# A change to a kernel

A Trainium2 kernel in raw Bass. Each change is traced through the code before it is run; then its result is given, and at the end why.

## The inputs

From the reference program:

~~~python
D_MODEL = 1024
BATCH = 1
SEQ = 1024
DEPTH = 1
MIX_WIDTH = D_MODEL
SB_HEADS = 8
SB_HEAD_DIM = 64
SB_WIDTH = SB_HEADS * SB_HEAD_DIM
SB_SCALE = SB_HEAD_DIM ** -0.5
MLA_HEADS = 4
QK_NOPE = 128
QK_ROPE = 64
V_DIM = 128
Q_LORA = 256
KV_LORA = 128
MLA_WIDTH = MLA_HEADS * V_DIM
MLA_SCALE = (QK_NOPE + QK_ROPE) ** -0.5
ROPE_BASE = 10000.0
IN_COLS = 3 * SB_WIDTH + Q_LORA + KV_LORA + QK_ROPE
D_FF = 4 * D_MODEL
BLOCK_Q = 128
NORM_EPS = 1e-6
_first_inputs = first_inputs
_narrow_inputs = first_inputs
DEPTH_2 = 2
BLOCK = 128
HEAD_DIM = 64
N_HEADS_FOX = 16
N_HEADS_DIL = 16
WIDTH_FOX = N_HEADS_FOX * HEAD_DIM
WIDTH_DIL = N_HEADS_DIL * HEAD_DIM
DIL_PATTERNS = ((128, 1), (512, 4), (2048, 16))
N_HEADS_RET = 4
RET_QK_DIM = 256
RET_V_DIM = 512
RET_CHUNK = 128
ROT_BASE = 10000.0
EPS = 1e-6
NEG = -1e30
N_EVEN = (DEPTH_2 + 1) // 2
N_ODD = DEPTH_2 // 2
EVEN_IN = 4 * WIDTH_FOX + N_HEADS_FOX + 4 * WIDTH_DIL
EVEN_MIX = WIDTH_FOX + WIDTH_DIL
f32 = jnp.float32
def setup_inputs(seed=0):
    out = dict(first_inputs(seed))
    for name, value in second_inputs(seed + 1).items():
        if name != "x":
            out[name + "_2"] = value
    return out
def setup_inputs(seed=0):
    import zlib
    import numpy as np
    out = dict(_drawn_inputs(seed))
    spreads = {}
    factors = {'even_norm_2': 8.0, 'even_b_f_2': 3.947, 'odd_norm_2': 64.0, 'final_norm_2': 7.38}
    for name, (base, spread) in spreads.items():
        noise = np.random.default_rng([zlib.crc32(name.encode()), seed]).standard_normal(out[name].shape)
        drawn = base * np.exp(spread * noise) if base else spread * noise
        out[name] = __import__('jax').numpy.asarray(drawn.astype(out[name].dtype))
    for name, factor in factors.items():
        out[name] = (out[name] * factor).astype(out[name].dtype)
    return out
~~~

## The kernel

This version passes the check below. Parts that the changes do not touch are left out, as marked.

~~~python
from contextlib import ExitStack
import numpy as np
import concourse.bass as bass
from concourse import mybir
ALU = mybir.AluOpType
ACT = mybir.ActivationFunctionType
F32 = mybir.dt.float32
FR = mybir.dt.float32r
BF16 = mybir.dt.bfloat16
I32 = mybir.dt.int32
P = 128
SEQ = 1024
D = 1024
KT = D // P
TT = SEQ // P
# ... lines 16 to 20 left out
MLA_HEADS, NOPE, ROPE, V_DIM = 4, 128, 64, 128
Q_LORA, KV_LORA = 256, 128
MLA_SCALE = (NOPE + ROPE) ** -0.5
LATENT_COLS = 2 * MLA_HEADS * (NOPE + ROPE) + MLA_HEADS * (NOPE + V_DIM)
# ... lines 25 to 30 left out
RET_HEADS, RET_QK, RET_V = 4, 256, 512
# ... lines 32 to 39 left out
        self.sem = sem
        self.base = 0
    def at(self, v):
        return v + self.base
# ... lines 44 to 65 left out
def program(nc, x, positions, attn_norm_g, w_in, q_a_norm_g, w_q_b, kv_a_norm_g, w_kv_b, sb_out_norm_g,
# ... lines 67 to 83 left out
    stored = sem("stored")
    squares = sem("squares")
    squares_dve = sem("squares_dve")
    mean_sq = sem("mean_sq")
# ... lines 88 to 90 left out
    normed = sem("normed")
# ... lines 92 to 94 left out
    w_raw = [sem(f"w_raw{i}") for i in range(5)]
    w_go = sem("w_go")
    w_hi = sem("w_hi")
    w_lo = sem("w_lo")
    w_used = sem("w_used")
    dense_done = sem("dense_done")
# ... lines 101 to 152 left out
    UH = sb0("u_hi", [P, KT, SEQ], FR)
    UL = sb0("u_lo", [P, KT, SEQ], FR)
# ... lines 155 to 196 left out
    def rstd_chain_act(act, v, ln, r):
        act.wait_ge(mean_sq.sem, mean_sq.at(1))
# ... lines 199 to 201 left out
    def rstd_chain_dve(dve, v, r, q):
        dve.wait_ge(root.sem, root.at(1))
        dve.wait_ge(mean_sq.sem, mean_sq.at(1))
# ... lines 205 to 217 left out
    def norm_stage(stage, segments, src=None, resident=None, dest=None, in_place=False, hi=None, lo=None, save=None,
# ... lines 219 to 222 left out
        W = sum(w for _, w, _ in segments)
# ... lines 224 to 238 left out
        with block:
            @block.sync
            def _(sp):
# ... lines 242 to 252 left out
                if save is not None:
                    sp.dma_start(save.rearrange("(t p) d -> p t d", p=P), xt[:]).then_inc(stored.sem, 16)
                    sp.wait_ge(stored.sem, stored.at(16))
                if dest is not None:
                    to = dest.rearrange("(t p) d -> p t d", p=P)
                    for t in range(TT):
                        sp.wait_ge(normed.sem, normed.at(t + 1))
# ... lines 260 to 272 left out
            def _(act):
# ... lines 274 to 282 left out
                if turning:
                    for t in range(TT):
                        for g in range(ng):
                            n = ng * t + g
                            act.wait_ge(turned.sem, turned.at(n + 1))
                            nc.scalar.activation(hi[place(t, g)], banks(n), ACT.Copy).then_inc(hi_done.sem, 1)
            @block.vector
            def _(dve):
# ... lines 291 to 304 left out
                last.then_inc(mean_sq.sem, 1)
                rstd_chain_dve(dve, v, r, q)
                dve.wait_ge(gain_in.sem, gain_in.at(16 * ns))
                def scale(t):
# ... lines 309 to 315 left out
                    last.then_inc(normed.sem, 1)
# ... lines 317 to 321 left out
                for t in range(TT):
                    if turning:
                        for g in range(ng):
                            n = ng * t + g
                            dve.wait_ge(hi_done.sem, hi_done.at(n + 1))
                            nc.vector.tensor_tensor(lo[place(t, g)], banks(n), hi[place(t, g)].bitcast(F32),
                                                    ALU.subtract).then_inc(lo_done.sem, 1)
# ... lines 329 to 331 left out
            def _(pe):
                if ahead is not None:
                    w_open_pe(pe, ahead[0], opening)
                if turning:
                    for t in range(TT):
                        pe.wait_ge(normed.sem, normed.at(t + 1))
# ... lines 338 to 349 left out
        if save is not None:
            stored.close(16)
# ... lines 352 to 354 left out
        normed.close(TT)
# ... lines 356 to 363 left out
    def turn_norm_stage(stage, segments, hi, lo, src=None, resident=None, save=None, ahead=None, opening=True,
                        beside=None, diagonal=None, pre=None):
# ... lines 366 to 368 left out
        W = sum(w for _, w, _ in segments)
        NK = W // P
# ... lines 371 to 373 left out
        gain_rows = sb("gain_rows", [NK, P])
        gains = sb("gains", [P, NK])
        junk = sb("junk", [P, W])
        junk_dve = sb("junk_dve", [P, W])
        phases = 1 if pre is None else 2
        stat = sb("stat", [P, 2 * phases, 5, ns, GT_])
        scaled = sb("scaled", [P, TT, ns, P]) if diagonal is None else diagonal
        pre_gains = None if pre is None else sb("pre_gains", [P, W])
        LAST = 2 * (phases - 1)
# ... lines 383 to 388 left out
        def place(n):
            g, k = divmod(n, NK)
            return (slice(None), k, slice(g * HALF, g * HALF + HALF))
        block = nc.Block()
        with block:
            @block.sync
            def _(sp):
# ... lines 396 to 398 left out
                if pre is not None:
                    sp.dma_start(pre_gains[:], pre.partition_broadcast(P)).then_inc(table_in.sem, 16)
# ... lines 401 to 409 left out
                if save is not None:
                    if pre is not None:
                        sp.wait_ge(rescaled.sem, rescaled.at(TT))
                    sp.dma_start(save.rearrange("(t p) d -> p t d", p=P), xt[:]).then_inc(stored.sem, 16)
                    sp.wait_ge(stored.sem, stored.at(16))
            @block.gpsimd
            def _(pool):
# ... lines 417 to 423 stand in the diff
                    beside(pool)
            @block.scalar
            def _(act):
# ... lines 427 to 437 left out
                def chain(j):
                    ss, v, ln, r, q = group_stat(j)
                    act.wait_ge(mean_sq.sem, mean_sq.at(j + 1))
                    nc.scalar.activation(ln, v, ACT.Ln).then_inc(ln_done.sem, 1)
                    act.wait_ge(ln_done.sem, ln_done.at(j + 1))
                    nc.scalar.activation(r, ln, ACT.Exp, scale=-0.5).then_inc(root.sem, 1)
                def squared_again(t):
                    ss, v, ln, r, q = group_stat(2 + t // GT_)
                    act.wait_ge(rescaled.sem, rescaled.at(t + 1))
                    act.wait_ge(squares.sem, squares.at(TT // 2 * ns + t))
                    nc.scalar.activation(junk[:], xt[:, t, :], ACT.Square, accum_out=ss[:, 0, t % GT_:t % GT_ + 1])\
                        .then_inc(squares.sem, 1)
                squared(0)
                chain(0)
                act.wait_ge(gain_turned.sem, gain_turned.at(1))
                nc.scalar.activation(gains[:], bank(7)[:, 0:NK], ACT.Copy).then_inc(gain_out.sem, 1)
                squared(1)
                act.wait_ge(gain_out.sem, gain_out.at(1))
                if pre is not None:
                    chain(1)
                    for t in range(GT_):
                        squared_again(t)
# ... lines 460 to 471 stand in the diff
            @block.vector
            def _(dve):
                def squared(g):
# ... lines 475 to 489 left out
                def mean(j):
# ... lines 491 to 493 left out
                    last.then_inc(mean_sq.sem, 1)
# ... lines 495 to 497 left out
                def chain(j):
                    ss, v, ln, r, q = group_stat(j)
                    dve.wait_ge(root.sem, root.at(j + 1))
                    dve.wait_ge(mean_sq.sem, mean_sq.at(j + 1))
                    nc.vector.tensor_tensor(q, r, r, ALU.mult).then_inc(newton.sem, 1)
                    dve.wait_ge(newton.sem, newton.at(4 * j + 1))
                    nc.vector.tensor_tensor(q, q, v, ALU.mult).then_inc(newton.sem, 1)
                    dve.wait_ge(newton.sem, newton.at(4 * j + 2))
                    nc.vector.tensor_scalar(q, q, -0.5, 1.5, ALU.mult, ALU.add).then_inc(newton.sem, 1)
                    dve.wait_ge(newton.sem, newton.at(4 * j + 3))
                    nc.vector.tensor_tensor(r, r, q, ALU.mult).then_inc(newton.sem, 1)
                    dve.wait_ge(newton.sem, newton.at(4 * j + 4))
                def diagonals(g):
                    ss, v, ln, r, q = group_stat(LAST + g)
                    for i, t in enumerate(GROUPS[g]):
# ... lines 513 to 515 left out
                        last.then_inc(normed.sem, 1)
# ... lines 517 to 521 left out
                def lo_of(n):
                    k = n % NK
                    dve.wait_ge(hi_done.sem, hi_done.at(n + 1))
                    nc.vector.scalar_tensor_tensor(out=lo[place(n)], in0=bank(n), scalar=gains[:, k:k + 1],
                                                   in1=hi[place(n)].bitcast(F32), op0=ALU.mult, op1=ALU.subtract)\
                        .then_inc(lo_done.sem, 1)
                squared(0)
                chain(0)
                if pre is None:
                    diagonals(0)
                squared(1)
                if pre is not None:
# ... lines 534 to 536 left out
                    chain(1)
# ... lines 538 to 540 left out
                    chain(2)
                    diagonals(0)
                    rescale(6)
                    rescale(7)
                dve.wait_ge(gain_out.sem, gain_out.at(1))
# ... lines 546 to 552 stand in the diff
            @block.tensor
            def _(pe):
                if ahead is not None:
                    w_open_pe(pe, ahead[0], opening)
                pe.wait_ge(gain_in.sem, gain_in.at(16 * ns))
                nc.tensor.transpose(bank(7)[:, 0:NK], gain_rows[:], ident[0:NK, 0:NK]).then_inc(gain_turned.sem, 1)
                pe.wait_ge(gain_out.sem, gain_out.at(1))
                for n in range(2 * NK):
                    g, k = divmod(n, NK)
                    if n >= 8:
                        pe.wait_ge(lo_done.sem, lo_done.at(n - 7))
                    for i, t in enumerate(GROUPS[g]):
                        if k == 0:
                            if src is not None:
                                pe.wait_ge(tile_in[t // 2].sem, tile_in[t // 2].at(16))
                            pe.wait_ge(normed.sem, normed.at(t + 1))
# ... lines 569 to 577 left out
        if save is not None:
            stored.close(16)
        squares.close(TT // 2 * ns + (TT if pre is not None else 0))
        squares_dve.close(TT // 2 * ns)
        if pre is not None:
            table_in.close(16)
            rescaled.close(TT)
        for m in (mean_sq, ln_done, root):
            m.close(2 * phases)
        newton.close(8 * phases)
        normed.close(TT)
        for m in (turned, hi_done, lo_done):
            m.close(2 * NK)
# ... lines 591 to 597 left out
    class Weights:
        def __init__(self, sb, slots, base=None):
            old = base.slots if base else 0
            self.slots = slots
            raw = sb("w_raw", [P, slots - old, SEQ])
            hi = sb("w_hi", [P, slots - old, SEQ], FR)
            lo = sb("w_lo", [P, slots - old, SEQ], FR)
            self.raw, self.hi, self.lo = (Slots((parts.parts if base else []) + [t[:, s, :] for s in range(slots - old)])
                                          for parts, t in zip((base.raw, base.hi, base.lo) if base else (0, 0, 0),
                                                              (raw, hi, lo)))
    def w_load(sp, w, it, per, u, parts):
        sp.wait_ge(w_lo.sem, w_lo.at(it * per + u + 1))
        for dst, src in parts(w.raw[:, u % w.slots, :]):
            sp.dma_start(dst, src).then_inc(w_raw[u % w.slots].sem, 16)
    def w_open_pool(pool, w):
        pool.sem_inc(w_lo.sem, w.slots)
    def w_open_pe(pe, w, opening=True):
        pe.sem_inc(w_used.sem, w.slots - (1 if opening else 0))
    def w_split(pool, w, it, per, u, loads=1, fresh=False):
        s = u % w.slots
        uses = per // w.slots
        pool.wait_ge(w_raw[s].sem, w_raw[s].at((it * uses + u // w.slots + 1) * 16 * loads))
        if not fresh:
            pool.wait_ge(w_used.sem, w_used.at(it * per + u + 1))
        pool.sem_inc(w_go.sem, 1)
        nc.gpsimd.tensor_copy(w.hi[:, s, :], w.raw[:, s, :]).then_inc(w_hi.sem, 1)
        pool.wait_ge(w_hi.sem, w_hi.at(it * per + u + 1))
        nc.gpsimd.tensor_tensor(w.lo[:, s, :], w.raw[:, s, :], w.hi[:, s, :].bitcast(F32),
                                ALU.subtract).then_inc(w_lo.sem, 1)
    def w_arrived(pe, w, it, per, u):
        pe.wait_ge(w_lo.sem, w_lo.at(it * per + u + 1 + w.slots))
    def w_close(w, rounds, per, opening=True):
        w_lo.close(rounds * per + w.slots)
        w_used.close(rounds * per + w.slots - (1 if opening else 0))
        w_hi.close(rounds * per)
        for s in range(w.slots):
            w_raw[s].close(rounds * (per // w.slots) * 16)
# ... lines 635 to 708 left out
    def stick_stage(stage, rounds, weight, bases, w):
        ctx = ExitStack()
        sb = allocator(ctx, stage)
        per = 3
        ND = 2 * per
        KN, QN, VN = (sb(name, [P, SEQ]) for name in ("k_next", "q_next", "v_next"))
# ... lines 715 to 742 left out
        def index(long, c):
            if long:
                return 2 * c - 1 if c else 0
            return 2 * c + 2 if c + 1 < NCY else 2 * NCY - 1
# ... lines 747 to 771 left out
        with block:
# ... lines 773 to 912 left out
            def _(act):
                def take_half(p, n, src):
# ... lines 915 to 922 left out
                    act.wait_ge(dense_done.sem, dense_done.at(ND * p + n + 1))
                    nc.scalar.activation(NEXT[u][:, half * HALF:(half + 1) * HALF], src, ACT.Copy,
                                         scale=SB_DIM ** -0.5 if u == 1 else 1.0).then_inc(dense_out.sem, 1)
                def split_of(p, hh, i):
# ... lines 927 to 930 left out
                    act.wait_ge(dense_out.sem, dense_out.at(ND * p + 2 + 2 * i))
# ... lines 932 to 944 left out
                def probs(long, c):
                    if c >= 2:
                        act.wait_ge(probs_turned.sem, probs_turned.at(3 * (c - 2) + (2 if long else 3)))
                    act.wait_ge(scores_taken.sem, scores_taken.at(index(long, c) + 1))
# ... lines 949 to 956 left out
                def rows_out(c):
                    hh, p, at = head_of(c), pair_of(c), 4 * (c % 4 // 2)
                    act.wait_ge(av_done.sem, av_done.at(3 * c + 3))
                    if c % CYCLES == 1:
                        act.wait_ge(stored.sem, stored.at(32 * p))
# ... lines 962 to 964 left out
                def store(p):
                    act.wait_ge(head_out.sem, head_out.at(4 * p + 4))
                    to = OM.rearrange("(t p) d -> p t d", p=P)[:, :, p * P:(p + 1) * P]
                    act.dma_start(to[:, 2:TT, :], Y[:, 0:TT - 2, :]).then_inc(stored.sem, 16)
                    act.dma_start(to[:, 0:2, :], Y[:, TT - 2:TT, :]).then_inc(stored.sem, 16)
# ... lines 970 to 1007 left out
                act.wait_ge(stored.sem, stored.at(32 * rounds))
            @block.vector
            def _(dve):
# ... lines 1011 to 1020 left out
                def later(long, c):
# ... lines 1022 to 1028 left out
                    if before >= 0:
                        dve.wait_ge(probs_ready.sem, probs_ready.at(index(long, before) + 1))
# ... lines 1031 to 1033 left out
                    nc.vector.tensor_tensor(r, S, r, ALU.subtract).then_inc(scores_taken.sem, 1)
# ... lines 1035 to 1057 left out
        w_hi.close(rounds * per)
        for m in w_raw[:per]:
            m.close(16 * rounds)
        step_pool.close(2)
        dense_done.close(ND * rounds)
        dense_out.close(ND * rounds)
# ... lines 1064 to 1075 left out
        stored.close(32 * rounds)
        ctx.close()
    def even_stage(stage, kinds, rounds, weight, bases, b_f, w, after):
        ctx = ExitStack()
        sb = allocator(ctx, stage)
        per = 4
        total = rounds * len(kinds)
        starts = [i * rounds for i in range(len(kinds))]
        QN, KN, VN, GN = (sb(name, [P, SEQ]) for name in ("q_next", "k_next", "v_next", "g_next"))
        NEXT = (QN, KN, VN, GN)
# ... lines 1086 to 1114 left out
        ND = 8
# ... lines 1116 to 1141 left out
        SPLIT_ACT = {first[1] + 7: (0, 0), first[2]: (0, 1), first[2] + 2: (0, 2),
                     first[3] + 5: (1, 0), first[3] + 6: (1, 1), first[3] + 7: (1, 2)}
        SPLIT_DVE = {first[2]: (0, 0), first[2] + 2: (0, 1), first[3] + 6: (1, 0), first[3] + 7: (1, 1)}
        GATE_ACT = {first[1] + 4: 0, first[1] + 5: 1, first[1] + 6: 2, first[2] + 3: 3}
# ... lines 1146 to 1151 stand in the diff
        with block:
            @block.sync
            def _(sp):
                for dst, src in cols(weight, 4 * WIDTH)(f_raw):
                    sp.dma_start(dst, src).then_inc(w_raw[4].sem, 16)
# ... lines 1157 to 1163 left out
                sp.wait_ge(w_lo.sem, w_lo.at(total * per + w.slots))
                for u in range(w.slots):
                    for dst, src in after(0, u)(w.raw[:, u, :]):
                        sp.dma_start(dst, src).then_inc(w_raw[u].sem, 16)
                sp.wait_ge(split_hi.sem, split_hi.at(6 * total))
                sp.wait_ge(split_lo.sem, split_lo.at(4 * total))
                for m in y_stored:
                    sp.wait_ge(m.sem, m.at(16 * rounds))
                rows_load(sp, (QN[:], KN[:]))
            def each_pair(engine, body, straight=False):
                n = len(kinds)
                body(kinds[0], kinds[0], 0, 2)
                for i, (kind, start) in enumerate(zip(kinds, starts)):
# ... lines 1177 to 1183 left out
                    for left in range(peeled, 0, -1):
                        pair = start + rounds - left
                        nxt = kind if left > 1 else kinds[i + 1] if i + 1 < n else None
                        body(kind, nxt, pair, min(total - 1 - pair, 2))
            @block.gpsimd
            def _(pool):
# ... lines 1190 to 1193 left out
                def split(pair, u):
                    s = u % w.slots
                    pool.wait_ge(w_raw[s].sem, w_raw[s].at((pair * 2 + u // 2 + 1) * 16))
                    pool.wait_ge(dense_done.sem, dense_done.at(ND * pair + 2 * u - 2))
                    pool.sem_inc(w_go.sem, 1)
                    nc.gpsimd.tensor_copy(w.hi[:, s, :], w.raw[:, s, :]).then_inc(w_hi.sem, 1)
                    pool.wait_ge(w_hi.sem, w_hi.at(pair * per + u + 1))
                    nc.gpsimd.tensor_tensor(w.lo[:, s, :], w.raw[:, s, :], w.hi[:, s, :].bitcast(F32),
                                            ALU.subtract).then_inc(w_lo.sem, 1)
                def normal(pair, g, i):
                    s = HALF_TILES * g + i
                    at = slice(offs[g % 2][i], offs[g % 2][i] + widths[g % 2][i])
                    pool.wait_ge(inverse_ready.sem, inverse_ready.at(NS * pair + s + 1))
# ... lines 1207 to 1213 stand in the diff
                        elif g == GROUPS - 1 and left >= 2:
                            split(it + 2, 0)
                        if g < GROUPS - 1 or nxt:
                            for i in range(HALF_TILES):
                                normal(it if g < GROUPS - 1 else it + 1, (g + 1) % GROUPS, i)
                        if g == 0:
                            pool.wait_ge(v_out_dve.sem, v_out_dve.at(2 * it + 2))
# ... lines 1221 to 1226 stand in the diff
                pool.wait_ge(w_raw[4].sem, w_raw[4].at(16))
                pool.sem_inc(w_go.sem, 1)
                nc.gpsimd.tensor_copy(f_hi, f_raw.rearrange("p (b c) -> p b c", c=HALF)).then_inc(forget_w.sem, 1)
                pool.wait_ge(forget_w.sem, forget_w.at(1))
                nc.gpsimd.tensor_tensor(f_lo, f_raw.rearrange("p (b c) -> p b c", c=HALF), f_hi.bitcast(F32),
                                        ALU.subtract).then_inc(forget_w.sem, 1)
                pool.wait_ge(forget_w.sem, forget_w.at(2))
                split(0, 2)
                split(0, 3)
                for i in range(HALF_TILES):
# ... lines 1237 to 1250 stand in the diff
                    return not (isinstance(pair, int) and NS * pair + s < 2)
                def eighth(pair, e, dst):
                    n, piece = e // 4, e % 4
# ... lines 1254 to 1260 left out
                    if piece == 3:
                        last.then_inc(dense_done.sem, 1)
                def turn_v(pair, g, bank):
                    if g == 0:
                        pe.wait_ge(dense_out.sem, dense_out.at(ND * pair + 6))
# ... lines 1266 to 1269 left out
                def scores(kind, pair, g, i, more):
# ... lines 1271 to 1277 left out
                    if qt in (4, 5) and hh == 0:
                        pe.wait_ge(dense_out.sem, dense_out.at(ND * pair + {4: 6, 5: 7}[qt]))
                        if qt == 4:
                            pe.wait_ge(v_out_dve.sem, v_out_dve.at(2 * pair + 2))
                    if qt in (4, 5) and hh == 1 and more:
                        pe.wait_ge(dense_out.sem, dense_out.at(ND * (pair + 1) + {4: 2, 5: 3}[qt]))
# ... lines 1284 to 1321 left out
                def attend(kind, nxt, it, left):
                    for n in range(NP):
# ... lines 1324 to 1336 left out
                        for e in eighths_at(n) if nxt else ():
                            half = e // 4
                            if e % 4 == 0:
                                if HALF_BANK[half] == 7:
                                    before = {0: 0, 3: 1, 4: 4, 7: 5}[half]
                                    pe.wait_ge(dense_out.sem, dense_out.at(ND * (it + 1) + before))
# ... lines 1343 to 1350 left out
                def forget():
                    pe.wait_ge(forget_w.sem, forget_w.at(2))
                    hi, lo = (f.rearrange("p b c -> p (b c)") for f in (f_hi, f_lo))
# ... lines 1354 to 1369 left out
                pe.wait_ge(dense_out.sem, dense_out.at(ND))
# ... lines 1371 to 1376 left out
            def _(act):
                act.dma_start(dilated[:], tables["dilated"]).then_inc(gain_in.sem, 16)
                def take_half(pair, n, bank):
                    u, half = n // 2, n % 2
                    act.wait_ge(dense_done.sem, dense_done.at(ND * pair + n + 1))
# ... lines 1382 to 1405 left out
                def gate(pair, i):
                    if i == 0:
                        act.wait_ge(dense_out.sem, dense_out.at(ND * pair + ND))
# ... lines 1409 to 1448 left out
                def attend(kind, nxt, it, left):
                    for n in range(NP):
# ... lines 1451 to 1471 left out
                        if n in SPLIT_ACT and nxt:
# ... lines 1473 to 1475 left out
                            elif i == 1:
                                act.wait_ge(dense_out.sem, dense_out.at(ND * (it + 1) + 4))
# ... lines 1478 to 1484 left out
                        if nxt == "fox" and n in (first[2], first[3] + 2):
                            hh = 0 if n == first[2] else 1
                            act.wait_ge(scores_taken.sem, scores_taken.at(NS * it + TT * (hh + 1)))
# ... lines 1488 to 1495 stand in the diff
                    part_out(it, GROUPS - 1)
                for n in range(4):
                    take_half(0, n, n % 4)
                for hh in range(2):
# ... lines 1500 to 1513 left out
                act.dma_start(NC, f_sum).then_inc(stored.sem, 16)
# ... lines 1515 to 1518 left out
                act.wait_ge(stored.sem, stored.at(16))
# ... lines 1520 to 1524 left out
                store(total, 1)
            @block.vector
            def _(dve):
                def gate(pair, i):
                    if i == 0:
                        dve.wait_ge(gate_exp.sem, gate_exp.at(4 * pair + 3))
                        nc.vector.scalar_tensor_tensor(out=GE[:], in0=GN[:], scalar=0.0, in1=GE[:], op0=ALU.min,
                                                       op1=ALU.subtract).then_inc(gate_step.sem, 1)
# ... lines 1533 to 1535 left out
                def split_of(pair, hh, i):
                    m, o = main(hh), main(1 - hh)
                    if i == 0:
                        dve.wait_ge(split_hi.sem, split_hi.at(6 * pair + 3 * hh + 1))
                        ins = nc.vector.tensor_tensor(QHL[o, hh, :], QN[m, :], QHL[m, hh, :].bitcast(F32),
                                                      ALU.subtract)
                    else:
                        dve.wait_ge(split_hi.sem, split_hi.at(6 * pair + 3 * hh + 2))
                        ins = nc.vector.tensor_tensor(KLO[m, hh, :], KN[m, :], KHH[m, hh, :].bitcast(F32),
                                                      ALU.subtract)
                    ins.then_inc(split_lo.sem, 1)
                def v_lo(pair, g, bank):
# ... lines 1548 to 1550 left out
                    nc.vector.tensor_tensor(VS[:, 0, at, SB_DIM:P], rows[:, :, 0:SB_DIM],
                                            VS[:, 0, at, 0:SB_DIM].bitcast(F32), ALU.subtract)
                    nc.vector.tensor_tensor(VS1[:, at, 0:SB_DIM], rows[:, :, SB_DIM:P],
                                            VS1[:, at, SB_DIM:P].bitcast(F32), ALU.subtract).then_inc(v_out_dve.sem, 1)
                def bounded(kind, pair, g, i):
# ... lines 1556 to 1566 left out
                    dve.sem_inc(dve_go.sem, 1)
# ... lines 1568 to 1578 left out
                def probs_lo(pair, n):
                    c0 = columns(n)
                    dve.wait_ge(probs_out_act.sem, probs_out_act.at(NP * pair + n + 1))
                    nc.vector.tensor_tensor(PTL[:, n % RING, c0:HALF], T[n % 2][:, c0:HALF],
                                            PTH[:, n % RING, c0:HALF].bitcast(F32), ALU.subtract)\
# ... lines 1584 to 1846 left out
        for it in range(2):
# ... lines 1848 to 1943 left out
    def latent_stage(stage, QN, KN, QRP, KRH, KRL, V, rows, x, g_sb):
# ... lines 1945 to 1952 left out
        W = SB_WIDTH
# ... lines 1954 to 1971 left out
        def index(long, c):
            if long:
                return 2 * c - 1 if c else 0
            return 2 * c + 2 if c + 1 < NCY else 2 * NCY - 1
# ... lines 1976 to 2204 left out
    READY = KT
    def rows_load(sp, buffers):
        for k in range(READY):
            if k >= 2:
                sp.wait_ge(lo_done.sem, lo_done.at(k - 1))
            sp.dma_start(buffers[k % 2], YT[k, :, :]).then_inc(y_raw[k % 2].sem, 16)
    def rows_hi(act, buffers, k):
        act.wait_ge(y_raw[k % 2].sem, y_raw[k % 2].at(16 * (k // 2 + 1)))
        nc.scalar.activation(UH[:, k, :], buffers[k % 2], ACT.Copy).then_inc(hi_done.sem, 1)
    def rows_lo(pool, buffers, k):
        pool.wait_ge(hi_done.sem, hi_done.at(k + 1))
        nc.gpsimd.tensor_tensor(UL[:, k, :], buffers[k % 2], UH[:, k, :].bitcast(F32), ALU.subtract)\
            .then_inc(lo_done.sem, 1)
# ... lines 2218 to 2222 left out
    def out_stage(stage, ktiles, weight, residual, X, from_dram, w, ahead, before_loads=None):
        ctx = ExitStack()
        sb = allocator(ctx, stage)
        per = ktiles // 2
# ... lines 2227 to 2234 left out
        with block:
# ... lines 2236 to 2242 left out
            def _(pe):
                if not ahead:
                    w_open_pe(pe, w)
                for it in range(2):
                    for u in range(per):
                        w_arrived(pe, w, it, per, u)
                        for kk in range(2):
                            k = 2 * u + kk
                            s = u % w.slots
                            if from_dram and k >= READY:
                                pe.wait_ge(lo_done.sem, lo_done.at(k - READY + 1))
                            rhs = (w.hi[:, s, kk * HALF:(kk + 1) * HALF], w.lo[:, s, kk * HALF:(kk + 1) * HALF])
                            for t in range(TT):
# ... lines 2256 to 2260 left out
                                if k == ktiles - 1:
                                    last.then_inc(dense_done.sem, 1)
            @block.scalar
            def _(act):
                def y_load(k):
                    if k >= READY + 2:
                        act.wait_ge(lo_done.sem, lo_done.at(k - READY - 1))
# ... lines 2268 to 2270 left out
                if from_dram:
                    y_load(READY)
                    for k in range(READY, ktiles):
                        if k + 1 < ktiles:
                            y_load(k + 1)
                        act.wait_ge(y_raw[k % 2].sem, y_raw[k % 2].at(16 * ((k - READY) // 2 + 1)))
# ... lines 2277 to 2280 left out
            def _(dve):
                dve.sem_inc(added.sem, TT)
                if from_dram:
                    for k in range(READY, ktiles):
                        dve.wait_ge(hi_done.sem, hi_done.at(k - READY + 1))
                        nc.vector.tensor_tensor(y(k)[1], yraw[:, k % 2, :], y(k)[0].bitcast(F32), ALU.subtract)\
                            .then_inc(lo_done.sem, 1)
                with dve.Fori(0, 2) as it:
                    for t in range(TT):
                        dve.wait_ge(dense_done.sem, dense_done.at(TT * it + t + 1))
# ... lines 2291 to 2304 left out
    def mlp_stage(stage, up, down, h, w):
# ... lines 2306 to 2309 left out
        per = 2 * GT_
# ... lines 2311 to 2315 left out
        with block:
# ... lines 2317 to 2323 left out
            def _(pe):
                for it in range(rounds):
                    for u in range(GT_):
                        w_arrived(pe, w, it, per, u)
                        for half in range(2):
# ... lines 2329 to 2331 left out
                            dense_unit(w, u, ps[:, n % 4, :], half, half == 0).then_inc(dense_done.sem, 1)
                    for half in range(2):
                        first = GT_ + 2 * half
                        for t0 in range(0, TT, 4):
                            for k in range(GT_):
# ... lines 2337 to 2342 left out
                                for t in range(t0, t0 + 4):
# ... lines 2344 to 2347 left out
                                    last = product(ps[:, 4 + t % 4, :],
                                                   (XH[:, k, t * P:t * P + P], XL[:, k, t * P:t * P + P]),
                                                   (w.hi[:, s, at], w.lo[:, s, at]), k == 0, k == GT_ - 1, opens)
# ... lines 2351 to 2353 left out
            def _(act):
                with act.Fori(0, rounds) as it:
                    for n in range(8):
                        act.wait_ge(dense_done.sem, dense_done.at(8 * it + n + 1))
# ... lines 2358 to 2363 left out
            def _(dve):
                dve.sem_inc(added.sem, 4)
                with dve.Fori(0, rounds) as it:
                    for n in range(8):
# ... lines 2368 to 2372 left out
                        nc.vector.tensor_tensor(XL[:, u, at], B[:, n % 2, :], XH[:, u, at].bitcast(F32),
                                                ALU.subtract).then_inc(lo_done.sem, 1)
# ... lines 2375 to 2382 left out
        for m in (dense_done, relu_done, square_done, hi_done, lo_done):
# ... lines 2384 to 2386 left out
    def retention_stage(stage, weight, w, after):
        ctx = ExitStack()
        sb = allocator(ctx, stage)
        per = 12
        NV = RET_V // P
        Q = sb("q", [P, 2, SEQ])
        K = sb("k", [P, 2, SEQ])
        COS = sb("cos", [P, SEQ])
        SIN = sb("sin", [P, SEQ])
# ... lines 2396 to 2401 stand in the diff
        GE = sb("ge", [P, SEQ])
        yT = sb("yT", [P, NV, SEQ])
        off = [sum((TT - i) * P for i in range(j)) for j in range(TT + 1)]
        PA = sb("weights", [P, off[TT]])
# ... lines 2406 to 2409 left out
        block = nc.Block()
        with block:
            @block.sync
            def _(sp):
# ... lines 2414 to 2430 stand in the diff
                    pool.wait_ge(w_raw[u].sem, w_raw[u].at(RET_HEADS * per // w.slots * 16 + 16))
                    pool.sem_inc(w_go.sem, 1)
                    nc.gpsimd.tensor_copy(w.hi[:, u, :], w.raw[:, u, :]).then_inc(w_hi.sem, 1)
# ... lines 2434 to 2439 stand in the diff
                    w_arrived(pe, w, it, per, u)
                    s, a = u % w.slots, u % 2
                    for parity in range(2):
                        for half in range(2):
                            dst = ps[:, 4 * (u // 2) + 2 * parity + half, :]
                            at = slice(half * HALF, half * HALF + HALF)
                            for kk in range(4):
                                k = 4 * a + kk
                                wc = slice(kk * RET_QK + parity, (kk + 1) * RET_QK, 2)
                                last = product(dst, (w.hi[:, s, wc], w.lo[:, s, wc]), (UH[:, k, at], UL[:, k, at]),
                                               k == 0, k == KT - 1, parity == 0 and half == 0 and kk == 0)
                            if a == 1:
                                last.then_inc(dense_done.sem, 1)
                narrow(0, 0)
                for it in range(RET_HEADS):
# ... lines 2455 to 2458 left out
                    def values(u):
                        w_arrived(pe, w, it, per, u)
                        s = u % w.slots
                        for kk in range(2):
                            k = 2 * (u - 4) + kk
                            rhs = (w.hi[:, s, kk * RET_V:(kk + 1) * RET_V], w.lo[:, s, kk * RET_V:(kk + 1) * RET_V])
                            for t in TOKENS:
# ... lines 2466 to 2470 left out
                                if k == KT - 1:
                                    last.then_inc(dense_done.sem, 1)
                    def wide(u):
                        w_arrived(pe, w, it, per, u)
                        for half in range(2):
                            n = 2 * (u - 8) + half
                            pe.wait_ge(dense_out.sem, dense_out.at(16 * it + TOKENS.index(n) + 1))
                            dense_unit(w, u, ps[:, n, :], half, half == 0).then_inc(dense_done.sem, 1)
# ... lines 2479 to 2494 left out
                    def turn_y(i):
                        pe.wait_ge(normed.sem, normed.at(TT * it + i + 1))
# ... lines 2497 to 2504 left out
                    for i in range(TT):
# ... lines 2506 to 2508 left out
                        if i >= 2:
                            pe.wait_ge(normed.sem, normed.at(TT * it + i - 1))
# ... lines 2511 to 2519 left out
                    if it + 1 < RET_HEADS:
# ... lines 2521 to 2524 left out
            def _(act):
                for it in range(RET_HEADS):
                    act.dma_start(DEC[:], tables["decay"][bass.ds(it, 1), :, :].rearrange("a p c -> (a p) c"))\
                        .then_inc(table_in.sem, 16)
                    for i, t in enumerate(TOKENS):
                        act.wait_ge(dense_done.sem, dense_done.at(24 * it + 8 + i + 1))
                        nc.scalar.activation(V[:, t, :], ps[:, t, :], ACT.Copy).then_inc(dense_out.sem, 1)
                    for j in range(NV):
                        for half in range(2):
                            n = 8 + 2 * j + half
                            act.wait_ge(dense_done.sem, dense_done.at(24 * it + 8 + n + 1))
# ... lines 2536 to 2548 left out
                    for i in range(TT):
                        st = stat[:, i, :]
                        act.wait_ge(stats_done.sem, stats_done.at(3 * (TT * it + i) + 3))
# ... lines 2552 to 2559 stand in the diff
            @block.vector
            def _(dve):
                dve.wait_ge(gain_in.sem, gain_in.at(32))
                with dve.Fori(0, RET_HEADS) as it:
                    for i, dst in enumerate((Q, K)):
                        for half in range(2):
# ... lines 2566 to 2568 left out
                            dve.wait_ge(dense_done.sem, dense_done.at(24 * it + 4 * i + 3 + half))
# ... lines 2570 to 2578 left out
                            nc.vector.tensor_tensor(dst[:, 0, at], dst[:, 0, at], tmp[:, 0, :], ALU.subtract)\
# ... lines 2580 to 2583 left out
                    def gate(j):
                        c = NV * it + j
                        dve.wait_ge(gate_exp.sem, gate_exp.at(4 * c + 3))
                        nc.vector.scalar_tensor_tensor(out=GE[:], in0=GT[:, j, :], scalar=0.0, in1=GE[:], op0=ALU.min,
                                                       op1=ALU.subtract).then_inc(gate_step.sem, 1)
# ... lines 2589 to 2607 left out
                    dve.wait_ge(stored.sem, stored.at(16 * it))
                    for i in range(TT):
# ... lines 2610 to 2615 left out
                        dve.sem_inc(dve_go.sem, 1)
# ... lines 2617 to 2633 left out
                        nc.vector.tensor_scalar(YN[:, i % 2, :], o, st[:, 6:7], r, ALU.subtract, ALU.mult)\
                            .then_inc(normed.sem, 1)
# ... lines 2636 to 2638 left out
        w_close(w, RET_HEADS, per)
        R_ = RET_HEADS
        gain_in.close(32)
        table_in.close(16 * R_)
        dense_done.close(24 * R_)
# ... lines 2644 to 2654 left out
    def weights_for(stage, slots, base=None):
# ... lines 2656 to 2666 left out
    X = residual.enter_context(nc.sbuf_tensor("residual_1", [P, TT, D], F32))
    C = X[:, 0:3, :].rearrange("p a b -> p (a b)").rearrange("p (t c) -> p t c", t=TT)
    RC, RS, QR, TR = (X[:, i, :] for i in range(3, 7))
    raw = X[:, 5:8, :].rearrange("p a b -> p (a b)")[:, 0:LATENT_COLS]
# ... lines 2671 to 2679 left out
    QN = sbm("qn", [P, MLA_HEADS, SEQ])
    KN = sbm("kn", [P, MLA_HEADS, SEQ])
    V = sbm("v", [P, TT, MLA_HEADS * V_DIM])
    with nc.sbuf_tensor("c_hi", [P, 3, SEQ], FR) as CH, nc.sbuf_tensor("c_lo", [P, 3, SEQ], FR) as CL:
        turn_norm_stage("nc", [(0, Q_LORA, flat(q_a_norm_g)), (Q_LORA, KV_LORA, flat(kv_a_norm_g))], resident=C,
                   hi=CH, lo=CL, beside=split_raw,
# ... lines 2686 to 2690 left out
    with residual:
        turn_norm_stage("no", [(0, SB_WIDTH, flat(mla_out_norm_g))], resident=X[:, :, SB_WIDTH:],
                   hi=UH[:, KT // 2:, :], lo=UL[:, KT // 2:, :], ahead=(w, KT // 2, out_unit(one(w_o))))
# ... lines 2694 to 2706 left out
    with nc.sbuf_tensor("residual_2", [P, TT, D], F32) as X:
# ... lines 2708 to 2711 left out
    with nc.sbuf_tensor("residual_3", [P, TT, D], F32) as X:
# ... lines 2713 to 2734 left out
~~~

## The check

Each version is built for the chip and then run in the instruction-level simulator with its race detector on. The run must end, and the outputs must be finite and agree with the reference within bounds. A version can fail by a data race, a semaphore race, a deadlock, NaN or inf, wrong values, a read of memory that it has not written, or a refusal by the build. The simulator fills memory that was never written with NaN and refuses most reads of bytes that still belong to an earlier tile.

## Change 1, to the kernel above

~~~diff
--- before.py
+++ after.py
@@ -417,7 +417,7 @@
                 if ahead is not None:
                     w, per, unit = ahead
                     w_open_pool(pool, w)
-                    pool.wait_ge(mean_sq.sem, mean_sq.at(LAST + 2))
+                    pool.wait_ge(normed.sem, normed.at(TT))
                     for u in range(w.slots):
                         w_split(pool, w, 0, per, u, fresh=True)
                 if beside is not None:
@@ -460,12 +460,13 @@
                     chain(2)
                     squared_again(4)
                     squared_again(5)
+                if pre is None:
+                    chain(1)
                 for n in range(2 * NK):
-                    if n == 1:
-                        if pre is not None:
-                            squared_again(6)
-                            squared_again(7)
-                        chain(LAST + 1)
+                    if pre is not None and n == 1:
+                        squared_again(6)
+                        squared_again(7)
+                        chain(3)
                     act.wait_ge(turned.sem, turned.at(n + 1))
                     nc.scalar.activation(hi[place(n)], bank(n), ACT.Copy, scale=gains[:, n % NK:n % NK + 1])\
                         .then_inc(hi_done.sem, 1)
@@ -546,7 +547,7 @@
                 for n in range(2 * NK):
                     if pre is not None and n == 1:
                         mean_again(1)
-                    if n == min(3, NK - 1):
+                    if n == (1 if pre is None else 2):
                         chain(LAST + 1)
                         diagonals(1)
                     lo_of(n)
@@ -1146,6 +1147,7 @@
         GATE_DVE = {first[1] + 7: 0, first[3]: 1}
         GATED_AT = {first[3] + 4: 0, 2: 1}
         STORE_AT = {first[3] + 5: 0, 3: 1}
+        ROWS_AT = (2, 4, 7, 9, 13, 15, 17, 19)
         def main(hh):
             return slice(hh * SB_DIM, (hh + 1) * SB_DIM)
         block = nc.Block()
@@ -1207,7 +1209,17 @@
                     pool.sem_inc(w_go.sem, 1)
                     nc.gpsimd.tensor_scalar(PB[g % 2][:, at], PB[g % 2][:, at], inv[:, s:s + 1], None, ALU.mult)\
                         .then_inc(probs_ready.sem, 1)
+                def split_ahead(u):
+                    pool.wait_ge(w_raw[u].sem, w_raw[u].at(total * 2 * 16 + 16))
+                    pool.sem_inc(w_go.sem, 1)
+                    nc.gpsimd.tensor_copy(w.hi[:, u, :], w.raw[:, u, :]).then_inc(w_hi.sem, 1)
+                    pool.wait_ge(w_hi.sem, w_hi.at(total * per + u + 1))
+                    nc.gpsimd.tensor_tensor(w.lo[:, u, :], w.raw[:, u, :], w.hi[:, u, :].bitcast(F32),
+                                            ALU.subtract).then_inc(w_lo.sem, 1)
                 def attend(kind, nxt, it, left):
+                    if not nxt:
+                        pool.wait_ge(dense_done.sem, dense_done.at(ND * total))
+                        w_open_pool(pool, w)
                     for g in range(GROUPS):
                         if g < GROUPS - 1 and left >= 1:
                             split(it + 1, g + 1)
@@ -1221,6 +1233,8 @@
                             pool.wait_ge(av_done.sem, av_done.at(NP * it))
                             pool.sem_inc(w_go.sem, 1)
                             nc.gpsimd.tensor_copy(VS[:, 1, :, :], VS1[:].bitcast(F32)).then_inc(v_moved.sem, 1)
+                        if not nxt and g in (1, 2):
+                            split_ahead(g - 1)
                         if not nxt:
                             for k in (2 * g, 2 * g + 1):
                                 rows_lo(pool, (QN[:], KN[:]), k)
@@ -1237,14 +1251,6 @@
                     normal(0, 0, i)
                 split(1, 0)
                 each_pair(pool, attend)
-                w_open_pool(pool, w)
-                for u in range(w.slots):
-                    pool.wait_ge(w_raw[u].sem, w_raw[u].at(total * 2 * 16 + 16))
-                    pool.sem_inc(w_go.sem, 1)
-                    nc.gpsimd.tensor_copy(w.hi[:, u, :], w.raw[:, u, :]).then_inc(w_hi.sem, 1)
-                    pool.wait_ge(w_hi.sem, w_hi.at(total * per + u + 1))
-                    nc.gpsimd.tensor_tensor(w.lo[:, u, :], w.raw[:, u, :], w.hi[:, u, :].bitcast(F32),
-                                            ALU.subtract).then_inc(w_lo.sem, 1)
             @block.tensor
             def _(pe):
                 def pair_starts(pair, s):
@@ -1488,8 +1494,8 @@
                             bias_in(it + 1, hh)
                         if n in STORE_AT:
                             store(it, STORE_AT[n])
-                        if not nxt and n % 3 == 2:
-                            rows_hi(act, (QN[:], KN[:]), n // 3)
+                        if not nxt and n in ROWS_AT:
+                            rows_hi(act, (QN[:], KN[:]), ROWS_AT.index(n))
                     if nxt:
                         free(it + 1, ND - 1)
                         take_half(it + 1, ND - 1, HALF_BANK[ND - 1])
@@ -2396,6 +2402,7 @@
         tmp = sb("tmp", [P, 2, HALF])
         rows = sb("rows", [P, 2, SEQ])
         ROWS = (rows[:, 0, :], rows[:, 1, :])
+        ROWS_AT = ((), (0, 1), (2,), (3,), (4, 5), (6,), (7,), ())
         TOKENS = (0, 2, 1, 3, 4, 6, 5, 7)
         V = sb("v", [P, TT, RET_V])
         GT = sb("gT", [P, NV, SEQ])
@@ -2414,17 +2421,15 @@
                 sp.dma_start(COS[:], tables["ret_cos"]).then_inc(gain_in.sem, 16)
                 sp.dma_start(SIN[:], tables["ret_sin"]).then_inc(gain_in.sem, 16)
                 w_load_all(sp, w, RET_HEADS, per, ret_unit(weight), True)
-                sp.wait_ge(stored.sem, stored.at(16 * 2))
-                rows_load(sp, ROWS)
                 sp.wait_ge(w_lo.sem, w_lo.at(RET_HEADS * per + w.slots))
                 for u in range(w.slots):
                     for dst, src in after(0, u)(w.raw[:, u, :]):
                         sp.dma_start(dst, src).then_inc(w_raw[u].sem, 16)
+                sp.wait_ge(stored.sem, stored.at(16 * 2))
+                rows_load(sp, ROWS)
             @block.gpsimd
             def _(pool):
                 w_split_all(pool, w, RET_HEADS, per, True)
-                for k in range(READY):
-                    rows_lo(pool, ROWS, k)
                 w_open_pool(pool, w)
                 pool.wait_ge(dense_done.sem, dense_done.at(24 * RET_HEADS))
                 for u in range(w.slots):
@@ -2434,6 +2439,8 @@
                     pool.wait_ge(w_hi.sem, w_hi.at(RET_HEADS * per + u + 1))
                     nc.gpsimd.tensor_tensor(w.lo[:, u, :], w.raw[:, u, :], w.hi[:, u, :].bitcast(F32),
                                             ALU.subtract).then_inc(w_lo.sem, 1)
+                for k in range(READY):
+                    rows_lo(pool, ROWS, k)
             @block.tensor
             def _(pe):
                 def narrow(it, u):
@@ -2552,8 +2559,8 @@
                         nc.scalar.activation(st[:, 9:10], st[:, 8:9], ACT.Ln).then_inc(ln_done.sem, 1)
                         act.wait_ge(ln_done.sem, ln_done.at(TT * it + i + 1))
                         nc.scalar.activation(st[:, 10:11], st[:, 9:10], ACT.Exp, scale=-0.5).then_inc(root.sem, 1)
-                        if it == RET_HEADS - 1:
-                            rows_hi(act, ROWS, i)
+                        for k in ROWS_AT[i] if it == RET_HEADS - 1 else ():
+                            rows_hi(act, ROWS, k)
                     act.wait_ge(y_out.sem, y_out.at(TT * it + TT))
                     act.dma_start(YT[bass.ds(it * NV, NV), :, :].rearrange("a p t -> p a t"), yT[:])\
                         .then_inc(stored.sem, 16)
~~~

### Trace

**1. Hunks in order.**
- `turn_norm_stage` pool: the wait before the ahead splits moves from `mean_sq.at(LAST + 2)` to `normed.at(TT)`.
- ScalarE: with `pre is None`, `chain(1)` moves ahead of the n loop; with `pre`, `chain(3)` stays at n == 1.
- VectorE: `chain(LAST + 1)` and `diagonals(1)` move to n == 1 (no `pre`) or n == 2.
- `even_stage`: new `ROWS_AT`; `split_ahead(0)` and `split_ahead(1)` enter the last `attend` at g = 1, 2, with `w_open_pool` behind a `dense_done` wait at its head; the tail block is removed; `rows_hi` trips move. Touched: w.raw/hi/lo, w_lo, w_hi, w_raw, hi_done.
- `retention_stage`: new `ROWS_AT`; SP loads the `after` weights before the rows; pool runs `rows_lo` last, so `w_open_pool` directly follows `w_split_all`; ScalarE runs `rows_hi` by table.

**2. Norm, no `pre`.** Can ScalarE's early `chain(1)` block? It waits `mean_sq.at(2)`. VectorE calls `squared(1)` before the gain_out wait, and ScalarE's own `squared(1)` is issued earlier. The body that increments `mean_sq` there is partly left out, but ScalarE's later work is not shown as an input. VectorE at n = 0 runs `lo_of(0)`, needing hi_done 1 from turned 1, which uses group 0 only. At n = 1 it needs root 2, now issued ahead of ScalarE's loop. For NK = 3, PE needs normed of group 1 at n = 3; it is produced at n = 1.

**3. Norm, with `pre`.** VectorE n = 1: `mean_again(1)`, then `lo_of(1)` waits hi_done 2. ScalarE n = 1: `squared_again(6)` and `(7)` need rescaled 7 and 8, issued by `rescale(6)` and `rescale(7)` before the loop; `chain(3)` needs mean_sq 4 from `mean_again(1)`; then hi(1). VectorE n = 2 needs root 4, already issued. No cycle. Pool's `normed.at(TT)` = 8 is reached after `diagonals(1)`, which shows no need of the split weights.

**4. Even stage, opening.** Before the last `attend`, w_lo stands at base + slots + total*per once every split lands. Could the opening's +2 count for an unfinished split? The new `pool.wait_ge(dense_done.sem, dense_done.at(ND * total))` stands first. The PE dense code that waits on w_lo is left out, but the last dense products consume the last split, so this wait also frees w.hi and w.lo. Dense work of the last pair is issued in the previous `attend` (`for e in eighths_at(n) if nxt`), and ScalarE takes half 7 before its last `attend`, so the wait asks for nothing from the last pair's pool work.

**5. Even stage, split and rows.** SP loads `after` before `rows_load`; `split_ahead` waits `total * 2 * 16 + 16`, exactly one more load per slot. The old `n % 3 == 2` with k up to 7 gives n up to 23, so the group starts are consistent with 0, 4, 12, 16. ScalarE n = 7 does rows_hi(2): load 2 waits lo_done 1, from pool g = 0, whose normals for group 1 are also needed by group 1's probabilities; v_out_dve is required already by the scores of tile 4. n = 13, k = 4: load 4 waits lo_done 3, pool g = 1, hi_done 3 from n = 7. n = 17, k = 6: lo_done 5, pool g = 2, hi_done 5 from n = 13. n = 19, k = 7: lo_done 6, hi_done 6 from n = 15. Every need is met by earlier work.

**6. Retention rows.** In the last head ScalarE does i = 1: k 0, 1; i = 2: 2; i = 3: 3; i = 4: 4, 5; i = 5: 6; i = 6: 7. That is 8 rows. Load k waits `lo_done.at(k - 1)`, protecting `buffers[k % 2]`. rows_lo(k) waits hi_done k + 1. Pool first waits dense_done 96, and ScalarE has already waited up to 24*it + 24 for the gates before i = 0, so UH is free too. `stored.at(32)` covers heads 0 and 1, eight YT rows; VectorE's `stored.at(16 * it)` keeps head 2's store behind those. No deadlock.

**7. Retention, removed neighbour.** Formerly between `w_split_all` and `w_open_pool` stood `rows_lo(pool, ROWS, k)`, each waiting `hi_done.at(k + 1)`. The first hi_done comes from ScalarE in the last head, after its dense_done 96 wait, hence after PE had passed every `w_arrived`. Those waits go with the move. Now the order is `w_split_all`, `w_open_pool`, then `pool.wait_ge(dense_done...96)`. Does anything still order the opening after the last split?

**8. Counts at that place.** per = 12, RET_HEADS = 4, so 48 splits. The last, it = 3, u = 11, ends with `tensor_tensor(...).then_inc(w_lo.sem, 1)` and no wait in `w_split`. Then `pool.sem_inc(w_lo.sem, w.slots)`. PE's last `w_arrived` waits 3*12 + 11 + 1 + slots = 48 + slots; SP waits the same value before overwriting w.raw. With the last split running, w_lo is 47 + slots; the opening alone lifts it to 47 + 2*slots, above both waits. The Trainium skill's page "PSUM — Partial Sum Buffer" states that sequencer-only semaphore operations wait only for dispatch of prior engine instructions, not completion. So PE may read w.lo of slot 11 % slots while GpSimd writes it, and SP may DMA over w.raw while it is read.

**9. Can another line close it?** `w_hi` is waited before the last `tensor_tensor`, so it covers only the hi half. The dense_done wait stands after the opening, the reverse of the even stage. The `w_split_all` body is left out; a wait at its end is possible, but none is printed, and `w_split` has none.

**10. Weighing.** Norm and even changes hold by the printed waits. The retention stage removes the only printed ordering between the last split's w_lo increment and the +slots opening. The same semaphore serves both, so the waits of PE and SP can be met by the wrong increments; a data race on w.lo or w.raw would be its consequence. The forecast is a semaphore race, with residual doubt over the unseen `w_split_all` and over how the checker orders a GpSimd sequencer increment against its engine.

Verdict before the run: it fails with a semaphore race (chance of passing: 36 in 100).

### Result

The version failed with a semaphore race.

~~~text
SemaphoreRace: SP (I-24203) waits for semaphore $127 w_lo >= 237, which can be met by Pool (I-24448) (incremented it to 236), Pool (I-24454) (incremented it to 237) and also by Pool (I-24448) (incremented it to 236), Pool (I-24455) (incremented it to 239): on hardware the wait may pass after either.
~~~

## Trying a fix

Steps 7 and 8 found this: with two slots, the last split's `tensor_tensor` raises `w_lo` from 236 to 237 and the adjacent `w_open_pool` raises it to 239. SP's wait for 237 cannot separate them; the opening must follow the `dense_done` wait.

~~~diff
--- before.py
+++ after.py
@@ -2431,6 +2431,6 @@
             def _(pool):
                 w_split_all(pool, w, RET_HEADS, per, True)
+                pool.wait_ge(dense_done.sem, dense_done.at(24 * RET_HEADS))
                 w_open_pool(pool, w)
-                pool.wait_ge(dense_done.sem, dense_done.at(24 * RET_HEADS))
                 for u in range(w.slots):
                     pool.wait_ge(w_raw[u].sem, w_raw[u].at(RET_HEADS * per // w.slots * 16 + 16))
~~~

`dense_done` reaches 96 only after PE has passed its last `w_arrived`, which counts the last split, so the opening becomes ordered after every increment that SP's wait counts. No total changes, and PE's last products do not need the opening. SP still loads the `after` weights first, so the following splits are fed. The remaining risk is a second race behind this one, in the moved rows of either stage; the printed waits make that less likely. Chance of passing: 84 in 100.

The patched version passed the check.

The pass confirms the cause, and the patch cures it: PE's last `w_arrived` counts the last split, so `dense_done` at 96 orders the opening behind it. The body of `w_split_all` and PE's calls of `wide` are left out; that there are 48 splits and 96 increments of `dense_done` is read from `w_close(w, RET_HEADS, per)` and `dense_done.close(24 * R_)`. The try's "must" is too strict: a Pool wait for `w_lo` at 48 + `w.slots` before the opening would order it as well; that was not run. The patch gives up no part of the change; only the opening comes later, in the order that the even stage's last `attend` already has. The even and norm hunks passed together with the rest, and no run tested them alone; the patched version was not run on a chip.

## Why change 1 failed

For a wait for at least a count, an increment that it did not count is safe when ordered after the wait, or after the increments that the wait counted. The opening was ordered after neither: by the Trainium skill's page "PSUM — Partial Sum Buffer", a sequencer's semaphore operation waits only for earlier engine work to be dispatched. Before the change, the `hi_done` waits of the eight `rows_lo` calls protected these lines. By that page a chip is exposed to overwritten weights as well; not run.

The trace in hindsight. The forecast of a semaphore race was right. Steps 7 and 8 decided it: they named the protection that moved away and the count that the opening lifts past both waits. Step 9 left open whether the unprinted `w_split_all` ends in a wait; the message shows that nothing orders the opening after the last increment. It also settles step 10's doubt: the checker treats Pool's own `sem_inc` as free to overtake its engine's increment. Step 4's reading of the even stage relied on dense code that is left out, and the patched version passes with those lines unchanged.

To carry over. When work is moved from between an engine's last completion increment and a bare `sem_inc` on the same semaphore, list the waits that leave with it, and check that some remaining order puts the `sem_inc` after that completion, or after every wait that counts it.
